# A change to a kernel

A Trainium2 kernel in Tile. Each change is traced through the code before it is run; then its result is given, and at the end why.

## The inputs

From the reference program:

~~~python
D_MODEL = 2048
BATCH = 1
SEQ = 256
DEPTH = 2
HEAD_DIM = 128
MIX_WIDTH = D_MODEL
N_HEADS_A = MIX_WIDTH // (2 * HEAD_DIM)
N_HEADS_B = MIX_WIDTH // (2 * HEAD_DIM)
N_HEADS_C = MIX_WIDTH // HEAD_DIM
N_KV_C = N_HEADS_C // 4
GRID_W = 64
NA_ROW_WIN = 8
NA_COL_WIN = 16
DILATED_BRANCHES = ((128, 1), (512, 4), (2048, 16))
C_RADIUS = 128
BAND_BLOCK = 128
D_FF = 4 * D_MODEL
NORM_EPS = 1e-6
NEG_INF = -1e30
kernel_name = "hybrid_natten_dilated_swa_encoder"
_drawn_inputs = setup_inputs
def setup_inputs(seed: int = 0) -> dict:
    key = jax.random.key(seed)
    ks = jax.random.split(key, 13)
    n_even = (DEPTH + 1) // 2
    n_odd = DEPTH // 2
    d = D_MODEL
    w_even_in = 3 * (N_HEADS_A + N_HEADS_B) * HEAD_DIM
    w_odd_in = (N_HEADS_C + 2 * N_KV_C) * HEAD_DIM
    f32 = jnp.float32
    return {
        'x': jax.random.normal(ks[0], (BATCH, SEQ, d), f32),
        'attn_norm': 1.0 + 0.02 * jax.random.normal(ks[1], (DEPTH, d), f32),
        'mlp_norm': 1.0 + 0.02 * jax.random.normal(ks[2], (DEPTH, d), f32),
        'w_mlp_in': jax.random.normal(ks[3], (DEPTH, d, D_FF), f32) * d ** -0.5,
        'w_mlp_out': jax.random.normal(ks[4], (DEPTH, D_FF, d), f32) * D_FF ** -0.5,
        'even_w_in': jax.random.normal(ks[5], (n_even, d, w_even_in), f32) * d ** -0.5,
        'even_rpb': 0.5 * jax.random.normal(ks[6], (n_even, N_HEADS_A, 2 * NA_ROW_WIN - 1, 2 * NA_COL_WIN - 1), f32),
        'even_w_out': jax.random.normal(ks[7], (n_even, MIX_WIDTH, d), f32) * MIX_WIDTH ** -0.5,
        'odd_w_qkv': jax.random.normal(ks[8], (n_odd, d, w_odd_in), f32) * d ** -0.5,
        'odd_sink': jax.random.normal(ks[9], (n_odd, N_HEADS_C), f32),
        'odd_w_out': jax.random.normal(ks[10], (n_odd, MIX_WIDTH, d), f32) * MIX_WIDTH ** -0.5,
        'final_norm': 1.0 + 0.02 * jax.random.normal(ks[11], (d,), f32),
    }
def setup_inputs(seed=0):
    import zlib
    import numpy as np
    out = dict(_drawn_inputs(seed))
    spreads = {}
    factors = {'attn_norm': 5.169, 'odd_sink': 2.797, 'final_norm': 2.896}
    for name, (base, spread) in spreads.items():
        noise = np.random.default_rng([zlib.crc32(name.encode()), seed]).standard_normal(out[name].shape)
        drawn = base * np.exp(spread * noise) if base else spread * noise
        out[name] = __import__('jax').numpy.asarray(drawn.astype(out[name].dtype))
    for name, factor in factors.items():
        out[name] = (out[name] * factor).astype(out[name].dtype)
    return out
~~~

## The kernel

This version passes the check below.

~~~python
from contextlib import ExitStack
import concourse.bass as bass
import concourse.tile as tile
from concourse import mybir
from concourse._compat import with_exitstack
F32 = mybir.dt.float32
F32R = mybir.dt.float32r
AF = mybir.ActivationFunctionType
ALU = mybir.AluOpType
AX = mybir.AxisListType
PSUM = bass.MemoryType.PSUM
P = 128
T = 256
D = 2048
KT = D // P
FF = 8192
NH = 16
NKV = 4
GRID = 64
NEG = -1e30
EPS = 1e-6
SCALE = 128.0 ** -0.5
TW = 384
HALF = KT // 2
RAW_BUFS = 6
PART_BUFS = 6
def slopes(n):
    return [2.0 ** (-8.0 * (i + 1) / n) for i in range(n)]
@with_exitstack
def encoder(ctx: ExitStack, tc: tile.TileContext, a: dict, outT: bass.AP):
    nc = tc.nc
    const = ctx.enter_context(tc.tile_pool(name="const", bufs=1))
    raw = ctx.enter_context(tc.tile_pool(name="raw", bufs=RAW_BUFS))
    whi = ctx.enter_context(tc.tile_pool(name="whi", bufs=PART_BUFS))
    wlo = ctx.enter_context(tc.tile_pool(name="wlo", bufs=PART_BUFS))
    work = ctx.enter_context(tc.tile_pool(name="work", bufs=3))
    acc_ps = ctx.enter_context(tc.tile_pool(name="acc_ps", bufs=3, space=PSUM))
    aux_ps = ctx.enter_context(tc.tile_pool(name="aux_ps", bufs=1, space=PSUM))
    xs = const.tile([P, KT, T], F32, name="xs")
    u = const.tile([P, KT, 2, T], F32R, name="u")
    g = const.tile([P, 5, KT], F32, name="g")
    tabs = const.tile([P, 3, TW], F32, name="tabs")
    mask_a = const.tile([P, GRID], F32, name="mask_a")
    sink = const.tile([P, NH], F32, name="sink")
    sink_neg = const.tile([P, NH], F32, name="sink_neg")
    ident = const.tile([P, P], F32, name="ident")
    ones = const.tile([P, P], F32, name="ones")
    eps = const.tile([P, 1], F32, name="eps")
    ssq = const.tile([P, T], F32, name="ssq")
    rb = const.tile([P, T], F32, name="rb")
    rb2 = const.tile([P, T], F32, name="rb2")
    rcol = const.tile([P, 2], F32, name="rcol")
    warmed = const.tile([P, 1], F32, name="warmed")
    nc.scalar.dma_start(g, a["gains"])
    nc.vector.memset(eps, EPS)
    nc.vector.memset(ones, 1.0)
    def warm(func, after):
        nc.scalar.activation(warmed, after, func)
    warm(AF.Sqrt, eps)
    def split(hi, lo, src):
        nc.scalar.activation(hi, src, AF.Copy)
        nc.vector.tensor_sub(lo, src, hi.bitcast(F32))
    AHEAD = 2
    pending = []
    loaded = []
    def need(units):
        for src in units:
            pending.extend([src[:, :HALF, :], src[:, HALF:, :]])
    def take_half():
        while pending and len(loaded) <= AHEAD:
            r = raw.tile([P, HALF, P], F32, name="r")
            nc.sync.dma_start(r, pending.pop(0))
            h = whi.tile([P, HALF, P], F32R, name="h")
            l = wlo.tile([P, HALF, P], F32R, name="l")
            split(h, l, r)
            loaded.append((h, l))
        return loaded.pop(0)
    def take_unit():
        return [take_half() for _ in range(2)]
    now = [0]
    tasks = []
    def later(steps, fn):
        tasks.append((now[0] + steps, len(tasks), fn))
        tasks.sort(key=lambda t: t[0])
    def run_due():
        while tasks and tasks[0][0] <= now[0]:
            tasks.pop(0)[2]()
    def tick():
        now[0] += 1
        run_due()
    def finish_tasks():
        while tasks:
            now[0] = max(now[0], tasks[0][0])
            run_due()
    def k_range(ps, parts, act, ks, first=True, last=True, summed=False):
        for k in ks:
            h, l = parts[k // HALF]
            start, stop = first and k == 0, last and k == KT - 1
            if summed:
                nc.tensor.matmul(ps[:, :T], h[:, k % HALF, :], act[:, k, 0, :], start=start, stop=False)
                nc.tensor.matmul(ps[:, :T], h[:, k % HALF, :], act[:, k, 1, :], start=False, stop=False)
            else:
                nc.tensor.matmul(ps, h[:, k % HALF, :], act[:, k].rearrange("p a t -> p (a t)"),
                                 start=start, stop=False)
            nc.tensor.matmul(ps[:, :T], l[:, k % HALF, :], act[:, k, 0, :], start=False, stop=stop)
            if k % 4 == 3:
                tick()
    def unit(done, act, srcs=1, summed=False):
        ps = acc_ps.tile([P, 2 * T], F32, name="acc")
        for i in range(srcs):
            k_range(ps, take_unit(), act[:, i * KT:(i + 1) * KT], range(KT), i == 0, i == srcs - 1, summed)
        done(ps)
    def some_units(done, act):
        ps = [acc_ps.tile([P, 2 * T], F32, name="acc") for _ in done]
        parts = []
        for i in range(len(done)):
            parts.append(take_unit())
            k_range(ps[i], parts[i], act, range(KT - 2))
        if act is not u:
            finish_tasks()
        for i in range(len(done)):
            k_range(ps[i], parts[i], act, range(KT - 2, KT))
            done[i](ps[i])
    def joined(ps):
        t = work.tile([P, T], F32, name="t", bufs=2)
        nc.scalar.activation(t, ps[:, T:], AF.Copy)
        z = work.tile([P, T], F32, name="z", bufs=4)
        nc.vector.tensor_add(z, ps[:, :T], t)
        return z
    def gained(k, which):
        x, gk = xs[:, k, :], g[:, which, k:k + 1]
        if which == 4:
            nc.scalar.activation(x, x, AF.Copy, scale=gk)
        else:
            nc.scalar.activation(u[:, k, 0, :], x, AF.Copy, scale=gk)
            nc.vector.scalar_tensor_tensor(u[:, k, 1, :], x, gk, u[:, k, 0, :].bitcast(F32),
                                           op0=ALU.mult, op1=ALU.subtract)
    def squares(k):
        if k == 0:
            nc.scalar.activation(ssq, xs[:, k, :], AF.Square)
        else:
            sq = work.tile([P, T], F32, name="sq", bufs=2)
            nc.scalar.activation(sq, xs[:, k, :], AF.Square)
            nc.vector.tensor_add(ssq, ssq, sq)
    norm = {"ready": False, "waiting": []}
    def finish_norm(last=None, to=None):
        ps = aux_ps.tile([P, 512], F32, name="m_ps", bufs=2)
        parts = [ssq] if last is None else [ssq, last]
        for j in range(2):
            for n, part in enumerate(parts):
                nc.tensor.matmul(ps[:, j:j + 1], part[:, j * P:(j + 1) * P], ones[:, 0:1],
                                 start=n == 0, stop=n == len(parts) - 1)
        r0, v, e = (work.tile([P, 2], F32, name=n, bufs=1) for n in ("r0", "v", "e"))
        nc.scalar.activation(r0, ps[:, :2], AF.Sqrt, bias=eps, scale=1.0 / D)
        nc.vector.tensor_scalar(v, ps[:, :2], 1.0 / D, EPS, op0=ALU.mult, op1=ALU.add)
        nc.vector.reciprocal(r0, r0)
        nc.vector.scalar_tensor_tensor(e, r0, -0.5, r0, op0=ALU.mult, op1=ALU.mult)
        nc.vector.tensor_mul(e, e, v)
        nc.vector.scalar_tensor_tensor(rcol, e, 1.5, r0, op0=ALU.add, op1=ALU.mult)
        diag = work.tile([P, 2, P], F32, name="diag", bufs=1)
        for j in range(2):
            nc.vector.tensor_scalar(diag[:, j, :], ident, rcol[:, j:j + 1], None, op0=ALU.mult)
        def along():
            out = aux_ps.tile([P, 512], F32, name="m_ps", bufs=2)
            nc.tensor.matmul(out[:, :T], ones, diag.rearrange("p j t -> p (j t)"), start=True, stop=True)
            to(out[:, :T])
        return along
    def norm_for_heads():
        def to(r):
            nc.vector.tensor_copy(rb, r)
            norm["ready"] = True
            while norm["waiting"]:
                norm["waiting"].pop(0)()
        later(2, finish_norm(to=to))
        warm(AF.Exp, rcol[:, 0:1])
    def norm_for_mlp():
        def to(r):
            nc.scalar.activation(rb2, r, AF.Square)
        later(2, finish_norm(to=to))
        norm["ready"] = False
    def head_parts(pool, name, bufs, scale, keep):
        def done(ps):
            z = joined(ps)
            def rest():
                nc.vector.scalar_tensor_tensor(z, z, scale, rb, op0=ALU.mult, op1=ALU.mult)
                w = pool.tile([P, 2, T], F32R, name=name, bufs=bufs)
                split(w[:, 0, :], w[:, 1, :], z)
                keep.append(w)
            if norm["ready"]:
                rest()
            else:
                norm["waiting"].append(rest)
        return done
    def value_pair(pool, keep):
        ps = acc_ps.tile([P, 2, T], F32, name="acc")
        for half in range(2):
            parts = take_unit()
            for kk in range(HALF):
                k = half * HALF + kk
                h, l = (w.rearrange("p k c -> p (k c)")[:, (kk % 4) * T:(kk % 4 + 1) * T] for w in parts[kk // 4])
                for j in range(2):
                    js = slice(j * P, (j + 1) * P)
                    for n, (x, y) in enumerate(((0, h), (0, l), (1, h))):
                        nc.tensor.matmul(ps[:, j, :], u[:, k, x, js], y,
                                         start=k == 0 and j == 0 and n == 0,
                                         stop=k == KT - 1 and n == 2, skip_group_check=True)
                if kk % 2 == 1:
                    tick()
        assert norm["ready"]
        w = pool.tile([P, 2, 2, T], F32R, name="v", bufs=1)
        for j in range(2):
            nc.scalar.activation(w[:, 0, j, :], ps[:, j, :], AF.Copy, scale=rcol[:, j:j + 1])
            nc.vector.scalar_tensor_tensor(w[:, 1, j, :], ps[:, j, :], rcol[:, j:j + 1],
                                           w[:, 0, j, :].bitcast(F32), op0=ALU.mult, op1=ALU.subtract)
        keep.append(w)
    def attend(pool, o, head, q, k, v, side, biases, sunk=False):
        def scores():
            if not q or not k:
                later(1, scores)
                return
            qh, kh, bias = q[0], k[0], biases()
            s_ps = aux_ps.tile([P, 2, T], F32, name="s_ps", bufs=2)
            for i in range(2):
                qs = slice(i * P, (i + 1) * P)
                for n, (x, y) in enumerate(((0, 0), (0, 1), (1, 0))):
                    nc.tensor.matmul(s_ps[:, i, :], qh[:, x, qs], kh[:, y, :], start=n == 0, stop=n == 2)
            s = pool.tile([P, 2, T], F32, name="s", bufs=2)
            st = pool.tile([P, 8], F32, name="st", bufs=4)
            rd = pool.tile([P, 2], F32, name="rd", bufs=4)
            for i in range(2):
                nc.vector.tensor_tensor_reduce(s[:, i, :], s_ps[:, i, :], bias[i], -1.0, 3e38,
                                               ALU.add, ALU.min, st[:, i:i + 1])
            nm, den = st[:, 0:2], st[:, 2:4]
            if sunk:
                nc.vector.tensor_scalar(nm, nm, sink_neg[:, head:head + 1], None, op0=ALU.min)
            for i in range(2):
                nc.scalar.activation(s[:, i, :], s[:, i, :], AF.Exp, bias=st[:, i:i + 1], scale=-1.0,
                                     accum_out=st[:, 2 + i:3 + i])
            if sunk:
                nc.scalar.activation(st[:, 6:8], nm, AF.Exp, bias=sink[:, head:head + 1])
                nc.vector.tensor_add(den, den, st[:, 6:8])
            nc.vector.reciprocal(rd, den)
            for i in range(2):
                nc.vector.tensor_scalar(s[:, i, :], s[:, i, :], rd[:, i:i + 1], None, op0=ALU.mult)
            later(LAG_P, lambda: weights(s))
        def weights(s):
            p_ps = aux_ps.tile([P, 2, T], F32, name="p_ps", bufs=1)
            for j in range(2):
                for i in range(2):
                    nc.tensor.transpose(p_ps[:, j, i * P:(i + 1) * P], s[:, i, j * P:(j + 1) * P], ident)
            pt = pool.tile([P, 2, 2, T], F32R, name="pt", bufs=2)
            split(pt[:, 0], pt[:, 1], p_ps)
            state["pt"] = pt
            state["at"] = now[0]
            try_values()
        def try_values():
            if not v or now[0] < state["at"] + LAG_O:
                later(1, try_values)
            else:
                values()
        def values():
            pt, vv = state["pt"], v[0]
            o_ps = aux_ps.tile([P, 512], F32, name="m_ps", bufs=2)
            n = 0
            for j in range(2):
                for x, y in ((0, 0), (0, 1), (1, 0)):
                    nc.tensor.matmul(o_ps[:, :T], vv[:, x, j, side * P:(side + 1) * P], pt[:, y, j, :],
                                     start=n == 0, stop=n == 5)
                    n += 1
            split(o[:, head, 0, :], o[:, head, 1, :], o_ps[:, :T])
        state = {}
        later(LAG_S, scores)
    LAG_S, LAG_P, LAG_O = 3, 4, 3
    def project_out(o, which):
        def done(c):
            def fn(ps):
                z = joined(ps)
                nc.vector.tensor_add(xs[:, c, :], xs[:, c, :], z)
                gained(c, which)
                squares(c)
            return fn
        some_units([done(c) for c in range(3)], o)
        for c in range(3, KT):
            unit(done(c), o)
            if c == 8:
                warm(AF.Sqrt, ssq[:, 0:1])
    def toeplitz(pool, slope, which):
        def fn():
            t = pool.tile([P, TW], F32, name="toep", bufs=2)
            nc.vector.scalar_tensor_tensor(t, tabs[:, 0, :], -slope, tabs[:, which, :],
                                           op0=ALU.mult, op1=ALU.add)
            return [t[:, P - P * i:P - P * i + T] for i in range(2)]
        return fn
    def mlp(layer, which_next):
        with tc.tile_pool(name=f"mlp{layer}", bufs=1) as pool:
            for b in range(2):
                hid = pool.tile([P, 2 * KT, 2, T], F32R, name="hid")
                def hidden(j):
                    def fn(ps):
                        z = joined(ps)
                        nc.vector.scalar_tensor_tensor(z, z, 0.0, z, op0=ALU.max, op1=ALU.mult)
                        split(hid[:, j, 0, :], hid[:, j, 1, :], z)
                    return fn
                def added(c, final):
                    def fn(ps):
                        z = ps[:, :T] if final else joined(ps)
                        y = work.tile([P, T], F32, name="y", bufs=1)
                        nc.vector.tensor_mul(y, z, rb2)
                        nc.vector.tensor_add(xs[:, c, :], xs[:, c, :], y)
                        if b == 1:
                            if final:
                                gained_last()
                            elif which_next == 4:
                                squares(c)
                                gained(c, which_next)
                            else:
                                gained(c, which_next)
                                squares(c)
                    return fn
                if b == 0:
                    some_units([hidden(0), hidden(1)], u)
                    later(2, norm_for_mlp)
                for j in range(2 if b == 0 else 0, 2 * KT):
                    unit(hidden(j), u)
                for c in range(KT):
                    final = which_next == 4 and b == 1 and c == KT - 1
                    unit(added(c, final), hid, srcs=2, summed=final)
    w0, w1 = a["even_w_in"], a["odd_w_qkv"]
    for p in range(8):
        base = 2 * p if p < 4 else 24 + 2 * (p - 4)
        for i in range(2):
            need([w0[base + i], w0[base + 8 + i]])
        need([a["even_w_v"][p, i] for i in range(2)])
    need([a["even_w_out"][c] for c in range(KT)])
    def mlp_units(layer):
        for b in range(2):
            need([a["w_mlp_in"][layer, b * 2 * KT + j] for j in range(2 * KT)])
            need([a["w_mlp_out"][layer, b, c, i] for c in range(KT) for i in range(2)])
    mlp_units(0)
    for p in range(2):
        need([w1[NH + 2 * p + i] for i in range(2)])
        need([a["odd_w_v"][p, i] for i in range(2)])
        need([w1[8 * p + i] for i in range(8)])
    need([a["odd_w_out"][c] for c in range(KT)])
    mlp_units(1)
    STARTERS = 3
    GROUPS = ((0, 2), (2, 4), (4, 8), (8, 12), (12, 16))
    starters = [[pending.pop(0) for _ in range(2)] for _ in range(STARTERS)]
    sps = [acc_ps.tile([P, 2 * T], F32, name="acc") for _ in range(STARTERS)]
    rs = [[raw.tile([P, HALF, P], F32, name="r") for _ in range(STARTERS)] for _ in range(2)]
    for k0, k1 in GROUPS:
        nc.sync.dma_start(xs[:, k0:k1, :], a["xT"][:, k0:k1, :])
        ks = slice(k0 % HALF, (k1 - 1) % HALF + 1)
        for i in range(STARTERS):
            nc.sync.dma_start(rs[k0 // HALF][i][:, ks, :], starters[i][k0 // HALF][:, ks, :])
    nc.gpsimd.dma_start(ident, a["ident"])
    nc.gpsimd.dma_start(mask_a, a["mask_a"])
    nc.gpsimd.dma_start(tabs, a["tabs"])
    nc.gpsimd.dma_start(sink, a["sink"].partition_broadcast(P))
    nc.gpsimd.tensor_scalar(sink_neg, sink, -1.0, None, op0=ALU.mult)
    hl = [None] * STARTERS
    for k0, k1 in GROUPS:
        ks = slice(k0 % HALF, (k1 - 1) % HALF + 1)
        if k0 % HALF == 0:
            hl = [(whi.tile([P, HALF, P], F32R, name="h"), wlo.tile([P, HALF, P], F32R, name="l"))
                  for _ in range(STARTERS)]
        for i in range(STARTERS):
            split(hl[i][0][:, ks, :], hl[i][1][:, ks, :], rs[k0 // HALF][i][:, ks, :])
            if i == 0:
                for k in range(k0, k1):
                    gained(k, 0)
        for i in range(STARTERS):
            h, l = hl[i]
            for k in range(k0, k1):
                nc.tensor.matmul(sps[i], h[:, k % HALF, :], u[:, k].rearrange("p a t -> p (a t)"),
                                 start=k == 0, stop=False)
                nc.tensor.matmul(sps[i][:, :T], l[:, k % HALF, :], u[:, k, 0, :], start=False, stop=k == KT - 1)
    def some_squares(gi):
        def fn():
            for k in range(4 * gi, 4 * gi + 4):
                squares(k)
        return fn
    for gi in range(4):
        later(1 + gi, some_squares(gi))
    later(8, norm_for_heads)
    with tc.tile_pool(name="attn0", bufs=1) as pool:
        o = pool.tile([P, NH, 2, T], F32R, name="o")
        sl = slopes(8)
        def grid_bias(h):
            def fn():
                rel = rels[h]
                return [rel[:, 2 - 2 * i:6 - 2 * i, :].rearrange("p j c -> p (j c)") for i in range(2)]
            return fn
        rels = []
        def make_grid_bias(h):
            rev = pool.tile([P, 6, GRID], F32, name="rev", bufs=1)
            for r in range(2):
                src = bass.AP(tensor=a["rpb"].tensor, offset=a["rpb"].offset + h * 465 + (5 - r) * 31 - 48,
                              ap=[[1, GRID], [31, 6], [1, GRID]])
                nc.gpsimd.dma_start(rev[r * GRID:(r + 1) * GRID], src)
            rel = pool.tile([P, 6, GRID], F32, name="rel", bufs=4)
            nc.gpsimd.tensor_tensor(rel, rev[:, :, ::-1], mask_a[:, None, :].to_broadcast([P, 6, GRID]),
                                    op=ALU.add)
            rels.append(rel)
        for h in range(2):
            make_grid_bias(h)
        for p in range(8):
            q, k, v = [[], []], [[], []], []
            for i in range(2):
                for j, (dst, name, sc) in enumerate(((q, "q", SCALE), (k, "k", 1.0))):
                    done = head_parts(pool, name, 2, sc, dst[i])
                    if p == 0 and 2 * i + j < STARTERS:
                        done(sps[2 * i + j])
                    else:
                        unit(done, u)
                h = 2 * p + i
                attend(pool, o, h, q[i], k[i], v, i,
                       grid_bias(h) if h < 8 else toeplitz(pool, sl[h - 8], 1))
            if p < 3:
                for h in range(2 * p + 2, 2 * p + 4):
                    make_grid_bias(h)
            value_pair(pool, v)
        project_out(o, 1)
        finish_tasks()
    mlp(0, 2)
    with tc.tile_pool(name="attn1", bufs=1) as pool:
        o = pool.tile([P, NH, 2, T], F32R, name="o")
        sl = slopes(16)
        for p in range(2):
            k, v = [[], []], []
            done = [head_parts(pool, "k", 2, 1.0, k[i]) for i in range(2)]
            if p == 0:
                some_units(done, u)
                later(2, norm_for_heads)
            else:
                for i in range(2):
                    unit(done[i], u)
            value_pair(pool, v)
            for i in range(8):
                h = 8 * p + i
                q = []
                unit(head_parts(pool, "q", 2, SCALE, q), u)
                attend(pool, o, h, q, k[i // 4], v, i // 4, toeplitz(pool, sl[h], 2), True)
        project_out(o, 3)
        finish_tasks()
    last_sq = work.tile([P, T], F32, name="last_sq", bufs=1)
    def gained_last():
        nc.scalar.activation(last_sq, xs[:, KT - 1, :], AF.Square)
        gained(KT - 1, 4)
    mlp(1, 4)
    def to(r):
        for k0, k1 in ((0, 1), (1, 2)) + tuple((k, k + 2) for k in range(2, KT, 2)):
            ks = slice(k0, k1)
            nc.vector.tensor_mul(xs[:, ks, :], xs[:, ks, :], r[:, None, :].to_broadcast([P, k1 - k0, T]))
            nc.sync.dma_start(outT[:, ks, :], xs[:, ks, :])
    finish_norm(last_sq, to)()
def _tables(np):
    d = np.abs(np.arange(P)[:, None] - np.arange(TW)[None, :] + P)
    count = (d <= 64).astype(np.int64) + (d % 4 == 0) + (d % 16 == 0)
    tabs = np.zeros((P, 3, TW), np.float32)
    tabs[:, 0] = d
    tabs[:, 1] = np.where(count > 0, np.log(np.maximum(count, 1)), NEG)
    tabs[:, 2] = np.where(d <= 128, 0.0, NEG)
    c = np.arange(P) % GRID
    start = np.clip(c - 8, 0, GRID - 16)
    col = np.arange(GRID)[None, :]
    inside = (col >= start[:, None]) & (col < start[:, None] + 16)
    return tabs, np.where(inside, 0.0, NEG).astype(np.float32)
def _units(np, w):
    k, n = w.shape
    return np.ascontiguousarray(w.reshape(k // P, P, n // P, P).transpose(2, 1, 0, 3))
def _value_units(np, w):
    k, n = w.shape
    return np.ascontiguousarray(
        w.reshape(2, KT // 2, P, n // T, T).transpose(3, 0, 2, 1, 4).reshape(n // T, 2, P, KT, P))
def kernel(**inputs):
    import numpy as np
    import concourse.bacc as bacc
    from concourse.bass_utils import run_bass_kernel_spmd
    x = {k: np.asarray(v) for k, v in inputs.items()}
    tabs, mask_a = _tables(np)
    gains = np.concatenate([np.stack([x["attn_norm"][i], x["mlp_norm"][i]]) for i in range(2)]
                           + [x["final_norm"][None]])
    host = {
        "xT": x["x"][0].T.reshape(KT, P, T).transpose(1, 0, 2),
        "gains": gains.reshape(5, KT, P).transpose(2, 0, 1),
        "tabs": tabs,
        "mask_a": mask_a,
        "ident": np.eye(P, dtype=np.float32),
        "rpb": x["even_rpb"][0][:, :, ::-1],
        "sink": x["odd_sink"][0],
        "even_w_in": _units(np, x["even_w_in"][0]),
        "even_w_v": np.concatenate([_value_units(np, x["even_w_in"][0][:, c:c + 1024]) for c in (2048, 5120)]),
        "odd_w_v": _value_units(np, x["odd_w_qkv"][0][:, 2560:]),
        "even_w_out": _units(np, x["even_w_out"][0]),
        "odd_w_qkv": _units(np, x["odd_w_qkv"][0]),
        "odd_w_out": _units(np, x["odd_w_out"][0]),
        "w_mlp_in": np.stack([_units(np, x["w_mlp_in"][i]) for i in range(2)]),
        "w_mlp_out": np.ascontiguousarray(
            x["w_mlp_out"].reshape(2, 2, 2, KT, P, KT, P).transpose(0, 1, 5, 2, 4, 3, 6)),
    }
    nc = bacc.Bacc("TRN2", target_bir_lowering=False, num_devices=1)
    arrays, args = {}, {}
    for name, v in host.items():
        v = np.ascontiguousarray(v)
        arrays[f"in_{name}"] = v
        args[name] = nc.dram_tensor(f"in_{name}", v.shape, mybir.dt.from_np(v.dtype), kind="ExternalInput").ap()
    outT = nc.dram_tensor("outT", (P, KT, T), F32, kind="ExternalOutput").ap()
    with tile.TileContext(nc) as tc:
        encoder(tc, args, outT)
    r = run_bass_kernel_spmd(nc, [arrays], core_ids=[0])
    got = r.results[0]["outT"]
    return np.ascontiguousarray(got.transpose(1, 0, 2).reshape(1, D, T).transpose(0, 2, 1))
~~~

## The check

Each version is built for the chip and then run in the instruction-level simulator with its race detector on. The run must end, and the outputs must be finite and agree with the reference within bounds. A version can fail by a data race, a semaphore race, a deadlock, NaN or inf, wrong values, a read of memory that it has not written, or a refusal by the build. The simulator fills memory that was never written with NaN and refuses most reads of bytes that still belong to an earlier tile. Tile gives a tile its slot at its first write; tiles of one tag take their slots in the order in which the code first writes them, while other ready work may be reordered; a deadlock over slots is found when the kernel is built. The race detector takes semaphore waits and drains, with what follows from them, as order. Queue order serves between TensorE's matmuls and transposes, except in the row-tile case below; on another engine it does not order a compute instruction's write after an earlier compute instruction's read, whatever the distance. It also counts as data races, when nothing orders them, two engines on one PSUM bank and 32-partition quadrant, reads included; two matmuls from different row tiles of one tiling mode into one bank and quadrant; and two Pool instructions in which different Q7 cores both read or both write the same 16 partitions, the cores being counted from each operand's start partition. A wait on an engine's compute instruction covers its earlier compute instructions. Most reads of SBUF or PSUM bytes last written under another tensor's name are refused, padding included.

## Change 1, to the kernel above

~~~diff
--- before.py
+++ after.py
@@ -23,7 +23,10 @@
 TW = 384
 HALF = KT // 2
 RAW_BUFS = 6
-PART_BUFS = 6
+PART_BUFS = 5
+LAGS_0 = (5,4,3)
+LAGS_1 = (4,5,3)
+LAGS_END = (3,3,2)
 def slopes(n):
     return [2.0 ** (-8.0 * (i + 1) / n) for i in range(n)]
 @with_exitstack
@@ -33,6 +36,7 @@
     raw = ctx.enter_context(tc.tile_pool(name="raw", bufs=RAW_BUFS))
     whi = ctx.enter_context(tc.tile_pool(name="whi", bufs=PART_BUFS))
     wlo = ctx.enter_context(tc.tile_pool(name="wlo", bufs=PART_BUFS))
+    held_w = ctx.enter_context(tc.tile_pool(name="held_w", bufs=3))
     work = ctx.enter_context(tc.tile_pool(name="work", bufs=3))
     acc_ps = ctx.enter_context(tc.tile_pool(name="acc_ps", bufs=3, space=PSUM))
     aux_ps = ctx.enter_context(tc.tile_pool(name="aux_ps", bufs=1, space=PSUM))
@@ -52,8 +56,8 @@
     rcol = const.tile([P, 2], F32, name="rcol")
     warmed = const.tile([P, 1], F32, name="warmed")
     nc.scalar.dma_start(g, a["gains"])
+    nc.vector.memset(ones, 1.0)
     nc.vector.memset(eps, EPS)
-    nc.vector.memset(ones, 1.0)
     def warm(func, after):
         nc.scalar.activation(warmed, after, func)
     warm(AF.Sqrt, eps)
@@ -63,20 +67,26 @@
     AHEAD = 2
     pending = []
     loaded = []
-    def need(units):
-        for src in units:
-            pending.extend([src[:, :HALF, :], src[:, HALF:, :]])
+    def need(units, held=0):
+        for i, src in enumerate(units):
+            pending.extend([(src[:, :HALF, :], HALF), (src[:, HALF:, :], HALF - 2 if i < held else HALF)])
     def take_half():
         while pending and len(loaded) <= AHEAD:
+            src, n = pending.pop(0)
             r = raw.tile([P, HALF, P], F32, name="r")
-            nc.sync.dma_start(r, pending.pop(0))
+            nc.sync.dma_start(r, src)
             h = whi.tile([P, HALF, P], F32R, name="h")
             l = wlo.tile([P, HALF, P], F32R, name="l")
-            split(h, l, r)
-            loaded.append((h, l))
+            split(h[:, :n, :], l[:, :n, :], r[:, :n, :])
+            tiles = [(h[:, k, :], l[:, k, :]) for k in range(n)]
+            if n < HALF:
+                h, l = (held_w.tile([P, 2, P], F32R, name=name) for name in ("hh", "hl"))
+                split(h, l, r[:, n:, :])
+                tiles += [(h[:, k, :], l[:, k, :]) for k in range(2)]
+            loaded.append((h, l, tiles))
         return loaded.pop(0)
     def take_unit():
-        return [take_half() for _ in range(2)]
+        return take_half()[2] + take_half()[2]
     now = [0]
     tasks = []
     def later(steps, fn):
@@ -94,15 +104,15 @@
             run_due()
     def k_range(ps, parts, act, ks, first=True, last=True, summed=False):
         for k in ks:
-            h, l = parts[k // HALF]
+            h, l = parts[k]
             start, stop = first and k == 0, last and k == KT - 1
             if summed:
-                nc.tensor.matmul(ps[:, :T], h[:, k % HALF, :], act[:, k, 0, :], start=start, stop=False)
-                nc.tensor.matmul(ps[:, :T], h[:, k % HALF, :], act[:, k, 1, :], start=False, stop=False)
+                nc.tensor.matmul(ps[:, :T], h, act[:, k, 0, :], start=start, stop=False)
+                nc.tensor.matmul(ps[:, :T], h, act[:, k, 1, :], start=False, stop=False)
             else:
-                nc.tensor.matmul(ps, h[:, k % HALF, :], act[:, k].rearrange("p a t -> p (a t)"),
+                nc.tensor.matmul(ps, h, act[:, k].rearrange("p a t -> p (a t)"),
                                  start=start, stop=False)
-            nc.tensor.matmul(ps[:, :T], l[:, k % HALF, :], act[:, k, 0, :], start=False, stop=stop)
+            nc.tensor.matmul(ps[:, :T], l, act[:, k, 0, :], start=False, stop=stop)
             if k % 4 == 3:
                 tick()
     def unit(done, act, srcs=1, summed=False):
@@ -115,6 +125,8 @@
         parts = []
         for i in range(len(done)):
             parts.append(take_unit())
+            if act is not u:
+                assert heads_done >= set(range(KT - 2))
             k_range(ps[i], parts[i], act, range(KT - 2))
         if act is not u:
             finish_tasks()
@@ -194,7 +206,7 @@
     def value_pair(pool, keep):
         ps = acc_ps.tile([P, 2, T], F32, name="acc")
         for half in range(2):
-            parts = take_unit()
+            parts = [take_half()[:2] for _ in range(2)]
             for kk in range(HALF):
                 k = half * HALF + kk
                 h, l = (w.rearrange("p k c -> p (k c)")[:, (kk % 4) * T:(kk % 4 + 1) * T] for w in parts[kk // 4])
@@ -213,7 +225,7 @@
             nc.vector.scalar_tensor_tensor(w[:, 1, j, :], ps[:, j, :], rcol[:, j:j + 1],
                                            w[:, 0, j, :].bitcast(F32), op0=ALU.mult, op1=ALU.subtract)
         keep.append(w)
-    def attend(pool, o, head, q, k, v, side, biases, sunk=False):
+    def attend(pool, o, head, q, k, v, side, biases, lags, sunk=False):
         def scores():
             if not q or not k:
                 later(1, scores)
@@ -242,7 +254,7 @@
             nc.vector.reciprocal(rd, den)
             for i in range(2):
                 nc.vector.tensor_scalar(s[:, i, :], s[:, i, :], rd[:, i:i + 1], None, op0=ALU.mult)
-            later(LAG_P, lambda: weights(s))
+            later(lags[1], lambda: weights(s))
         def weights(s):
             p_ps = aux_ps.tile([P, 2, T], F32, name="p_ps", bufs=1)
             for j in range(2):
@@ -254,7 +266,7 @@
             state["at"] = now[0]
             try_values()
         def try_values():
-            if not v or now[0] < state["at"] + LAG_O:
+            if not v or now[0] < state["at"] + lags[2]:
                 later(1, try_values)
             else:
                 values()
@@ -268,9 +280,10 @@
                                      start=n == 0, stop=n == 5)
                     n += 1
             split(o[:, head, 0, :], o[:, head, 1, :], o_ps[:, :T])
+            heads_done.add(head)
         state = {}
-        later(LAG_S, scores)
-    LAG_S, LAG_P, LAG_O = 3, 4, 3
+        later(lags[0], scores)
+    heads_done = set()
     def project_out(o, which):
         def done(c):
             def fn(ps):
@@ -280,6 +293,7 @@
                 squares(c)
             return fn
         some_units([done(c) for c in range(3)], o)
+        heads_done.clear()
         for c in range(3, KT):
             unit(done(c), o)
             if c == 8:
@@ -331,21 +345,25 @@
         for i in range(2):
             need([w0[base + i], w0[base + 8 + i]])
         need([a["even_w_v"][p, i] for i in range(2)])
-    need([a["even_w_out"][c] for c in range(KT)])
+    need([a["even_w_out"][c] for c in range(KT)], 3)
     def mlp_units(layer):
         for b in range(2):
-            need([a["w_mlp_in"][layer, b * 2 * KT + j] for j in range(2 * KT)])
+            need([a["w_mlp_in"][layer, b * 2 * KT + j] for j in range(2 * KT)],
+                 2 if b == 0 else 0)
             need([a["w_mlp_out"][layer, b, c, i] for c in range(KT) for i in range(2)])
     mlp_units(0)
     for p in range(2):
-        need([w1[NH + 2 * p + i] for i in range(2)])
+        need([w1[NH + 2 * p + i] for i in range(2)], 2 if p == 0 else 0)
         need([a["odd_w_v"][p, i] for i in range(2)])
         need([w1[8 * p + i] for i in range(8)])
-    need([a["odd_w_out"][c] for c in range(KT)])
+    need([a["odd_w_out"][c] for c in range(KT)], 3)
     mlp_units(1)
+    wps = aux_ps.tile([P, 512], F32, name="m_ps", bufs=2)
+    for _ in range(10):
+        nc.tensor.matmul(wps[:, :P], ones, ones, start=True, stop=True)
     STARTERS = 3
     GROUPS = ((0, 2), (2, 4), (4, 8), (8, 12), (12, 16))
-    starters = [[pending.pop(0) for _ in range(2)] for _ in range(STARTERS)]
+    starters = [[pending.pop(0)[0] for _ in range(2)] for _ in range(STARTERS)]
     sps = [acc_ps.tile([P, 2 * T], F32, name="acc") for _ in range(STARTERS)]
     rs = [[raw.tile([P, HALF, P], F32, name="r") for _ in range(STARTERS)] for _ in range(2)]
     for k0, k1 in GROUPS:
@@ -415,7 +433,7 @@
                         unit(done, u)
                 h = 2 * p + i
                 attend(pool, o, h, q[i], k[i], v, i,
-                       grid_bias(h) if h < 8 else toeplitz(pool, sl[h - 8], 1))
+                       grid_bias(h) if h < 8 else toeplitz(pool, sl[h - 8], 1), LAGS_0)
             if p < 3:
                 for h in range(2 * p + 2, 2 * p + 4):
                     make_grid_bias(h)
@@ -440,7 +458,8 @@
                 h = 8 * p + i
                 q = []
                 unit(head_parts(pool, "q", 2, SCALE, q), u)
-                attend(pool, o, h, q, k[i // 4], v, i // 4, toeplitz(pool, sl[h], 2), True)
+                attend(pool, o, h, q, k[i // 4], v, i // 4, toeplitz(pool, sl[h], 2),
+                       LAGS_1 if h < NH - 3 else LAGS_END, True)
         project_out(o, 3)
         finish_tasks()
     last_sq = work.tile([P, T], F32, name="last_sq", bufs=1)
~~~

### Trace

1. Hunks in order.
- `PART_BUFS` goes from 6 to 5 (tags `h`, `l`); three lag tuples are added.
- New SBUF pool `held_w`, bufs=3.
- The memsets of `ones` and `eps` are swapped.
- `need`/`take_half`/`take_unit`: pending entries become (AP, n). A held second half is split into `h[:, :6]` plus a [P,2,P] pair `hh`/`hl`. `take_unit` returns 16 pairs.
- `k_range` indexes `parts[k]`.
- `some_units` gains an assert on `heads_done`.
- `value_pair` takes `[:2]` of each half.
- `attend` takes `lags`; `values` adds its head to `heads_done`; `project_out` clears it.
- `need` calls get held counts 3, 2, 2, 3, 2.
- `wps` in tag `m_ps`, ten matmuls on `ones`; `starters` takes `[0]`.
- Attend calls pass LAGS_0, LAGS_1, LAGS_END.

2. Space. `h` and `l` tiles are 8·128·4 = 4096 bytes per partition, so one slot fewer in each frees 8192. `hh` and `hl` are 1024 bytes each, 3 slots, so 6144. The net is 2048 bytes less. PSUM: acc 3, `m_ps` 2, `s_ps` 2, `p_ps` 1 = 8 banks. `wps` shares an existing tag, so there is no growth.

3. Do the starters deadlock with 5 slots? Groups (0,2), (2,4), (4,8) use three `h` tiles. At k0=8 three more are made. The first writes take slots 4, 5, and then the slot of round-1 tile 0. The matmuls on that tile for k 0..7 are issued before `split(hl[2]...)` of group (8,12), and they need only earlier splits and `gained(k<8)`. There is no cycle. The `l` tag is the same. `raw` still has 6 slots for 6 tiles.

4. Steady state of `take_half`. `while pending and len(loaded) <= AHEAD` leaves 2 loaded after each pop. Entering `take_unit` with [a,b]: load c, pop a; load d, pop b. Unread tiles are a,b,c,d = 4, within 5. `value_pair` also takes two and then reads both. The first call after the starters loads three, then one: again 4.

5. `some_units` with three units. Does a held tile still pin a slot? `k_range(..., range(KT - 2))` reads k 0..13. k=8..13 come from `h[:, 0..5]`, and k=14, 15 from `hh`/`hl`. So both `h` tiles of a unit have their last reader before the next `take_unit`. Held pairs are 3 of 3 slots for `even_w_out` and `odd_w_out`, 2 for the others. Once unit 2 is taken, the two prefetched halves belong to unit 3, which is not held (`i < held`). The next held group is first written only while the end of the preceding list is consumed, long after `k_range(..., range(KT - 2, KT))`. That closes it.

6. Do the held counts meet the right consumers? Pending order: even_w_out 0..2 meets `project_out`'s three; w_mlp_in 0,1 meets `hidden(0), hidden(1)` at b=0; w1[16], w1[17] meet the two `k` units of p=0; then odd_w_out 0..2, and mlp again. `value_pair` reads whole `h`, `l`, and its entries have held=0, n=8, so all 8 columns are written. In held halves `h[:, 6:8]` is unwritten, but no list entry points there. `tiles` is built before `h, l` are rebound. `hh` and `hl` are F32R, written by ACT and DVE as before; r[:, 6:] was loaded by the full DMA.

7. `wps`. `ones` is memset by DVE before it, and Tile orders that write before the matmuls. Ten start=True fp32 writes hit one bank from one engine; the Trainium skill's PSUM page states that matmuls complete in program order. It has no reader, so its release follows the matmuls; `finish_norm` later takes an `m_ps` slot and starts with start=True. No unwritten byte is read. `warm` still follows the memset of `eps`.

8. Lags, layer 0, p=0. `later(8, norm_for_heads)`, `along` at 10. Scores of h0 poll from 5, h1 from 4+5=9. At 10 `along` was inserted at 8, before the retries, so `rest` writes q and k first; then both scores run. Four `z` tiles wait in 4 slots. `value_pair` ends at 12 with ready set. Weights at 14, values at 17; `s` and `pt` have 2 slots for two heads.

9. Middle pair, base T: q_a 4, k_a 8, attend, scores 13, weights 17. q_b 12, k_b 16, scores 21, weights 25. `v` is appended after tick 24; values at 25 and 28. The next q is written at 28, after both q reads (13, 21); the next `v` at 48. `rel` has 4 slots: heads 6,7 are made at p=2, after heads 2,3 were read. The counts hold.

10. Assert in layer 0. Head 13 finishes at tick 28 of its pair frame, that is 4 into pair 7, well before `project_out`. Heads 14, 15 are read only after `finish_tasks()`. `heads_done.clear()` comes after that, so no layer-0 head is added late.

11. Layer 1, base B after `value_pair`. Head h: attend at 4h+4, scores 4h+8, weights 4h+13, values 4h+16. Scores run in the last tick of the next unit, before its `done`, so q needs two slots at most. `s`: s_(h+2) at 4h+16 follows the transposes at 4h+13. `pt` overlaps at most one other. Switching p: h7 scores at 36, the new k[0] is written after tick 36 and k[1] at 40; old k[1] was last read at 36. h7 values are at 44, and the new `v` is written after 48. The single `v` slot therefore closes without a cycle.

12. Tail, base B1. i=4 (h12): scores 24, weights 29, values 32. i=5 (h13, LAGS_END): attend 24, scores 27, weights 30, values 32. i=6: 31, 34, 36. i=7: attend 32, scores 35, weights 38, values 40. `s`: s_5 at 27 takes s_3's slot, read at 25; s_6 at 31 takes s_4's, read at 29. `pt`: pt_5 at 30 takes pt_3's, read at 28; pt_6 at 34 comes after pt_4 and pt_5 are both read, at 32.

13. Is the assert met in layer 1? Tick 32 is k=15 of head 15's own unit and runs before `project_out`. Both values at 32 run there, so heads 0..13 are in the set when `assert heads_done >= set(range(KT - 2))` is evaluated, with no tick to spare. Heads 14, 15 finish during the ticks 33..41 or in `finish_tasks()`, before k=14, 15 are read.

14. Arguments: `lags` is positional before `sunk`; both calls match. The matmul operands are the same [P,128] slices as before. The arithmetic is unchanged.

15. Weighing: no fault was found. The riskiest places are the five-slot parts with held halves, closed by `hh`/`hl` feeding k=14, 15, and the read of head 13, closed by its values at tick 32. The forecast is a pass.

Verdict before the run: it passes the check (chance of passing: 93 in 100).

### Result

The version passed the check.

## Why change 1 passed

A near version read memory that it had not written, or went out of bounds:

~~~text
RuntimeError: Attempt to read data for sbuf tensor o_10972 (id: 1695) accessed memory that's potentially conflicting with
  - hid_7685 (line 304, id: 1181)
~~~

From that version to this one:

~~~diff
--- before.py
+++ after.py
@@ -25,4 +25,7 @@
 RAW_BUFS = 6
 PART_BUFS = 5
+LAGS_0 = (5,4,3)
+LAGS_1 = (4,5,3)
+LAGS_END = (3,3,2)
 def slopes(n):
     return [2.0 ** (-8.0 * (i + 1) / n) for i in range(n)]
@@ -123,4 +126,6 @@
         for i in range(len(done)):
             parts.append(take_unit())
+            if act is not u:
+                assert heads_done >= set(range(KT - 2))
             k_range(ps[i], parts[i], act, range(KT - 2))
         if act is not u:
@@ -221,5 +226,5 @@
                                            w[:, 0, j, :].bitcast(F32), op0=ALU.mult, op1=ALU.subtract)
         keep.append(w)
-    def attend(pool, o, head, q, k, v, side, biases, sunk=False):
+    def attend(pool, o, head, q, k, v, side, biases, lags, sunk=False):
         def scores():
             if not q or not k:
@@ -250,5 +255,5 @@
             for i in range(2):
                 nc.vector.tensor_scalar(s[:, i, :], s[:, i, :], rd[:, i:i + 1], None, op0=ALU.mult)
-            later(LAG_P, lambda: weights(s))
+            later(lags[1], lambda: weights(s))
         def weights(s):
             p_ps = aux_ps.tile([P, 2, T], F32, name="p_ps", bufs=1)
@@ -262,5 +267,5 @@
             try_values()
         def try_values():
-            if not v or now[0] < state["at"] + LAG_O:
+            if not v or now[0] < state["at"] + lags[2]:
                 later(1, try_values)
             else:
@@ -276,7 +281,8 @@
                     n += 1
             split(o[:, head, 0, :], o[:, head, 1, :], o_ps[:, :T])
+            heads_done.add(head)
         state = {}
-        later(LAG_S, scores)
-    LAG_S, LAG_P, LAG_O = 5, 4, 3
+        later(lags[0], scores)
+    heads_done = set()
     def project_out(o, which):
         def done(c):
@@ -288,4 +294,5 @@
             return fn
         some_units([done(c) for c in range(3)], o)
+        heads_done.clear()
         for c in range(3, KT):
             unit(done(c), o)
@@ -427,5 +434,5 @@
                 h = 2 * p + i
                 attend(pool, o, h, q[i], k[i], v, i,
-                       grid_bias(h) if h < 8 else toeplitz(pool, sl[h - 8], 1))
+                       grid_bias(h) if h < 8 else toeplitz(pool, sl[h - 8], 1), LAGS_0)
             if p < 3:
                 for h in range(2 * p + 2, 2 * p + 4):
@@ -452,5 +459,6 @@
                 q = []
                 unit(head_parts(pool, "q", 2, SCALE, q), u)
-                attend(pool, o, h, q, k[i // 4], v, i // 4, toeplitz(pool, sl[h], 2), True)
+                attend(pool, o, h, q, k[i // 4], v, i // 4, toeplitz(pool, sl[h], 2),
+                       LAGS_1 if h < NH - 3 else LAGS_END, True)
         project_out(o, 3)
         finish_tasks()
~~~

The weak point is layer 1's `project_out`. `some_units` reads heads 0 to 13 of `o` for k 0 to 13, and only then calls `finish_tasks()`. Python order decides: a read emitted before the write of that head finds no data there. This follows from the code.

Count ticks from the end of the second `value_pair`. Head 13's `attend` comes at 24, and `project_out` starts after tick 32.

- Near version, lags 5, 4, 3: scores 29, weights 33, values 36. The first output unit ticks at k=3, 7 and 11 (33, 34, 35) and then reads k=13, before head 13 is written. Head 12 ends at 32, in time.
- This version: `LAGS_1 if h < NH - 3 else LAGS_END` gives head 13 the lags 3, 3, 2: scores 27, weights 30, values 32. Head 12 with 4, 5, 3 also ends at 32. `assert heads_done >= set(range(KT - 2))` would stop the trace otherwise.

The message names a read of `o_10972` on bytes conflicting with `hid_7685`. That fits layer 1's `o` lying where the first MLP's `hid` was; head 13 is the likely slice, since the message names none. Layer 0 keeps 5, 4, 3 safely: head 13 ends four ticks into the last pair, 20 before `project_out`.

On a chip. No chip run of this version is shown, and a pass in the simulator leaves that open.

The trace in hindsight. The forecast was right. Steps 12 and 13 decided it: heads 12 and 13 both finish at 32, before the assert and the reads. Recounting gives the same figures, including 8192 bytes freed against 6144 added, four unread halves against five slots, three held pairs, and ticks 33 to 41 for heads 14 and 15. The near run confirms that late values of a head before k=13 are a real hazard; the pass settles the tail order and the build-time slot doubts of steps 3, 4, 5 and 11 for the simulator. No step rested on left-out lines.

To carry over. When delayed callbacks emit the writes of a tile, recount for the last heads, with the new lags, that each write is emitted before the first read of that slice, since a read emitted earlier gets no ordering from the later write.
